# A change to a kernel

A Trainium2 kernel in raw Bass. Each change is traced through the code before it is run; then its result is given, and at the end why.

## The inputs

From the reference program:

~~~python
D_MODEL = 1024
BATCH = 1
SEQ = 1024
DEPTH = 1
GRID_W = 64
CTX_LEN = 256
EPS = 1e-6
GLA_HEADS = 4
GLA_DK = D_MODEL // 16
GLA_DV = D_MODEL // 8
GLA_QK = GLA_HEADS * GLA_DK
GLA_V = GLA_HEADS * GLA_DV
GLA_RANK = 16
GLA_TAU = 16.0
GLA_CHUNK = 16
GDN_HEADS = 4
GDN_DK = D_MODEL // 8
GDN_DV = D_MODEL // 8
GDN_QK = GDN_HEADS * GDN_DK
GDN_V = GDN_HEADS * GDN_DV
GDN_CONV_DIM = 2 * GDN_QK + GDN_V
CONV_W = 3
GDN_CHUNK = 64
D_MIX = GLA_V + GDN_V
D_FF = 4 * D_MODEL
PROJ_WIDTHS = (GLA_QK, GLA_QK, GLA_V, GLA_V, GLA_RANK, GDN_CONV_DIM, GDN_V, 2 * GDN_HEADS, 2 * GDN_HEADS)
PROJ_DIM = GLA_QK * 2 + GLA_V * 2 + GLA_RANK + GDN_CONV_DIM + GDN_V + 4 * GDN_HEADS
kernel_name = "hybrid_gla_gdn_prefix_dit"
_drawn_inputs = setup_inputs
def setup_inputs(seed: int = 0) -> dict:
    key = jax.random.key(seed)
    ks = jax.random.split(key, 20)
    f32 = jnp.float32
    def nrm(k, shape, scale):
        return jax.random.normal(k, shape, f32) * scale
    x = nrm(ks[0], (BATCH, SEQ, D_MODEL), 1.0)
    c = nrm(ks[1], (BATCH, D_MODEL), 1.0)
    ctx = nrm(ks[2], (BATCH, CTX_LEN, D_MODEL), 1.0)
    c_ctx = nrm(ks[3], (D_MODEL,), 1.0)
    w_ada = nrm(ks[4], (DEPTH, D_MODEL, 6 * D_MODEL), 0.5 * D_MODEL ** -0.5)
    b_ada = nrm(ks[5], (DEPTH, 6 * D_MODEL), 0.01)
    norm1_g = 1.0 + nrm(ks[6], (DEPTH, D_MODEL), 0.02)
    norm2_g = 1.0 + nrm(ks[7], (DEPTH, D_MODEL), 0.02)
    w_in = nrm(ks[8], (DEPTH, D_MODEL, PROJ_DIM), D_MODEL ** -0.5)
    gla_w_lr = nrm(ks[9], (DEPTH, 2, GLA_RANK, GLA_QK), GLA_RANK ** -0.5)
    gla_b_lr = nrm(ks[10], (DEPTH, 2, GLA_QK), 0.1)
    gdn_conv_w = nrm(ks[11], (DEPTH, CONV_W, GDN_CONV_DIM), CONV_W ** -0.5)
    gdn_a_log = jnp.log(jax.random.uniform(ks[12], (DEPTH, 2, GDN_HEADS), f32, 1.0, 16.0))
    dt = jnp.exp(jax.random.uniform(ks[13], (DEPTH, 2, GDN_HEADS), f32, math.log(1e-3), math.log(1e-1)))
    gdn_dt_bias = dt + jnp.log(-jnp.expm1(-dt))
    gla_norm_g = 1.0 + nrm(ks[14], (DEPTH, GLA_DV), 0.02)
    gdn_norm_g = 1.0 + nrm(ks[15], (DEPTH, GDN_DV), 0.02)
    w_out = nrm(ks[16], (DEPTH, D_MIX, D_MODEL), D_MIX ** -0.5)
    w_ff1 = nrm(ks[17], (DEPTH, D_MODEL, D_FF), D_MODEL ** -0.5)
    w_ff2 = nrm(ks[18], (DEPTH, D_FF, D_MODEL), D_FF ** -0.5)
    final_norm_g = 1.0 + nrm(ks[19], (D_MODEL,), 0.02)
    return {"x": x, "c": c, "ctx": ctx, "c_ctx": c_ctx, "w_ada": w_ada, "b_ada": b_ada,
            "norm1_g": norm1_g, "norm2_g": norm2_g, "w_in": w_in, "gla_w_lr": gla_w_lr,
            "gla_b_lr": gla_b_lr, "gdn_conv_w": gdn_conv_w, "gdn_a_log": gdn_a_log,
            "gdn_dt_bias": gdn_dt_bias, "gla_norm_g": gla_norm_g, "gdn_norm_g": gdn_norm_g,
            "w_out": w_out, "w_ff1": w_ff1, "w_ff2": w_ff2, "final_norm_g": final_norm_g}
def setup_inputs(seed=0):
    import zlib
    import numpy as np
    out = dict(_drawn_inputs(seed))
    spreads = {}
    factors = {'ctx': 3.652,
     'c_ctx': 5.712,
     'b_ada': 3.335,
     'norm1_g': 7.681,
     'norm2_g': 19.709,
     'gla_b_lr': 8.0,
     'gla_norm_g': 29.598,
     'gdn_norm_g': 29.979,
     'final_norm_g': 8.16}
    for name, (base, spread) in spreads.items():
        noise = np.random.default_rng([zlib.crc32(name.encode()), seed]).standard_normal(out[name].shape)
        drawn = base * np.exp(spread * noise) if base else spread * noise
        out[name] = __import__('jax').numpy.asarray(drawn.astype(out[name].dtype))
    for name, factor in factors.items():
        out[name] = (out[name] * factor).astype(out[name].dtype)
    return out
~~~

## The kernel

This version passes the check below. Parts that the changes do not touch are left out, as marked.

~~~python
from contextlib import ExitStack
import numpy as np
import concourse.bass as bass
from concourse import mybir
F32 = mybir.dt.float32
F32R = mybir.dt.float32r
ALU = mybir.AluOpType
ACT = mybir.ActivationFunctionType
AX = mybir.AxisListType
P = 128
D = 1024
KT = D // P
NLAT, NCTX = 1024, 256
NTOK = NLAT + NCTX
TL, TC = NLAT // P, NCTX // P
NT = TL + TC
C = 64
NH = 4
# ... lines 19 to 33 left out
class Alloc:
    def __init__(self, nc, ctx, tag=""):
        self.nc, self.ctx, self.tag, self.sems = nc, ctx, tag, []
    def sb(self, name, shape, dt=F32):
        return self.ctx.enter_context(self.nc.sbuf_tensor(name, shape, dt))
    def ps(self, name, shape, dt=F32):
        return self.ctx.enter_context(self.nc.psum_tensor(name, shape, dt))
    def sem(self, name):
        if not self.sems:
            self.ctx.callback(self.clear_sems)
        self.sems.append(self.nc.alloc_semaphore(name=self.tag + name))
        return self.sems[-1]
# ... lines 46 to 56 left out
def modulate_phase(nc, A, K, S):
    with ExitStack() as ctx:
# ... lines 59 to 62 left out
        xs = m.sb("xs", [P, NT, D])
        junk = m.sb("square", [P, D])
        wa = m.sb("wa", [P, SLOTS, NEARLY])
        rows = m.sb("rows", [P, P])
        craw = m.sb("craw", [P, 2, KT])
        modrow = m.sb("modrow", [P, 512])
        ss = m.sb("ss", [P, NT])
        var = m.sb("var", [P, NT])
        lnv = m.sb("lnv", [P, NT])
# ... lines 72 to 96 left out
        def _(sp):
# ... lines 98 to 101 left out
            def load_w(k):
                if k >= SLOTS:
                    sp.wait_ge(w_used, k - SLOTS + 1)
                sp.dma_start(wa[:, k % SLOTS], wv[:, k, 0:NEARLY]).then_inc(ld_w[k % SLOTS], 16)
# ... lines 106 to 122 left out
        def _(act):
# ... lines 124 to 127 left out
            def square(t):
                act.wait_ge(ld_x[t], 16)
                if t:
                    act.wait_ge(ss_done, t)
                act.activation(junk[:], xs[:, t], ACT.Square, accum_out=ss[:, t:t + 1]).then_inc(ss_done, 1)
            def rsqrt(s):
                t0, n = segs[s]
                act.wait_ge(var_done, s + 1)
                act.activation(lnv[:, t0:t0 + n], var[:, t0:t0 + n], ACT.Ln).then_inc(ln_done, 1)
                act.wait_ge(ln_done, s + 1)
                act.activation(rstd[:, t0:t0 + n], lnv[:, t0:t0 + n], ACT.Exp, scale=-0.5).then_inc(rstd_done, 1)
# ... lines 139 to 152 left out
        def _(dve):
# ... lines 154 to 163 left out
            def low(u):
                k, s = units[u]
                t0, n = segs[s]
                dve.wait_ge(hi_done, u + 1)
                dve.tensor_tensor(K.hlo[:, k, t0 * P:(t0 + n) * P], hf[:, u % NB, :n * P],
                                  K.hhi[:, k, t0 * P:(t0 + n) * P].bitcast(F32), ALU.subtract).then_inc(lo_dve, 1)
# ... lines 170 to 239 left out
def project_phase(nc, A, K, S):
    with ExitStack() as ctx:
        m = Alloc(nc, ctx, "proj_")
        W = 256
# ... lines 244 to 253 left out
        whi = m.sb("whi", [P, 2, KT, W], F32R)
        wlo = m.sb("wlo", [P, 2, KT, W], F32R)
# ... lines 256 to 365 left out
        def _(pool):
            pool.memset(eps[:], EPS).then_inc(init_done, 1)
            pool.memset(raT[:], 1.0).then_inc(init_done, 1)
            def store_conv(i):
                u, j = conv_tiles[i]
                head = UNITS[u][3] + j
                if kinds[i] != "v":
                    n = n_norm(i)
                    pool.wait_ge(n_done, n + 1)
                    dst = S["k"] if kinds[i] == "k" else S["q"]
# ... lines 376 to 380 left out
                if kinds[i] != "q":
                    dst, head = turned_store(i)
# ... lines 383 to 397 left out
            for u, (kind, _, _, h0) in enumerate(UNITS):
                if kind in ("ka", "qa"):
                    for j in range(2):
                        pool.wait_ge(main_out, out_by[(u, kind, j)])
                        dst = S["ga_k"] if kind == "ka" else S["ga_q"]
# ... lines 403 to 408 left out
            for u, (kind, _, _, h0) in enumerate(UNITS):
                if kind in ("va", "gate"):
                    for t in range(TL if kind == "gate" else NT):
                        pool.wait_ge(main_out, out_by[(u, kind, t)])
                        dst = (S["va"][pos_of(t), :, h0 * P:h0 * P + W] if kind == "va"
# ... lines 414 to 516 left out
        def _(dve):
# ... lines 518 to 600 left out
            for i, (u, kind, j, s) in enumerate(outs):
                if kind == "lr":
                    dve.wait_ge(lr_ln, j + 1)
                    dve.scalar_tensor_tensor(lr_x[:, j % 2], lr_x[:, j % 2], 0.0, lr_e[:],
                                             ALU.min, ALU.subtract).then_inc(lr_done, 1)
# ... lines 606 to 614 left out
                if kind == "gate":
                    late_out((u - NU + 4) * TL + j)
# ... lines 617 to 622 stand in the diff
            pe.wait_ge(init_done, 2)
            def late_columns(g):
# ... lines 625 to 630 left out
                for k in range(KT):
                    q = slice(32 * (k % 4), 32 * (k % 4) + 32)
                    last = pe.matmul(ps_sq[q, 2 * (g % 2), :P], K.csil[:, k, :], w[:, k, :], start=(k < 4), stop=(k >= 4))
                last.then_inc(ar_ready, 1)
            def late_turn(g):
                pe.wait_ge(ar_out, g + 1)
                pe.matmul(ps_sq[:, 1, g:g + 1], arow[:, g % 2], K.sel[:, 8:9], start=True, stop=True).then_inc(sel_done, 1)
# ... lines 638 to 674 left out
            for i, (u, kind, j, s) in enumerate(outs):
# ... lines 676 to 698 left out
                else:
                    t0, n = SEG[s]
                    cs = slice(j * P, (j + 1) * P)
                    for k in range(KT):
                        last = mm3(pe, ps_main[:, i % 3, :n], whi[:, b, k, cs], wlo[:, b, k, cs],
                                   K.hhi[:, k, t0:t0 + n], K.hlo[:, k, t0:t0 + n], k == 0, k == KT - 1)
# ... lines 705 to 711 left out
def mix_phase(nc, A, K, S):
    LAST = LEVELS - 1
# ... lines 714 to 721 stand in the diff
        gcol, egc = m.sb("gcol", [P, 2, NT, NH]), m.sb("egc", [P, 2, NT, NH])
# ... lines 723 to 732 left out
        xs, xt, ys, tt = (m.sb("gdn_" + n, [P, 2, NH, C]) for n in ("xs", "xt", "ys", "tt"))
# ... lines 734 to 738 left out
        bs = m.sb("bs", [P, 3, 2, P])
# ... lines 740 to 751 stand in the diff
        ld_kc, ld_qc = two("ld_kc"), two("ld_qc")
# ... lines 753 to 756 left out
        kk_ready, kkb_done, at_done = two("kk_ready"), two("kkb_done"), two("at_done")
        x0m_done, x0t_done, x0_ready, x0_out = two("x0m_done"), two("x0t_done"), two("x0_ready"), two("x0_out")
        y_ready, y_done, pp_ready = two("y_ready"), two("y_done"), two("pp_ready")
        x_done, xt_done = two("x_done"), two("xt_done")
        bv_done, kd_done, qd_done = m.sem("bv_done"), m.sem("kd_done"), m.sem("qd_done")
        ks_ready, qs_done, r_done, tr_ready = m.sem("ks_ready"), m.sem("qs_done"), m.sem("r_done"), m.sem("tr_ready")
        dl_done, ds_ready, sta_done, st_done = m.sem("dl_done"), m.sem("ds_ready"), two("sta_done"), two("st_done")
        o_ready, o_out = m.sem("o_ready"), two("o_out")
        b_ready, b_out = m.sem("b_ready"), m.sem("b_out")
        sub_done, exp_done, wl_done = m.sem("sub_done"), m.sem("exp_done"), m.sem("wl_done")
        sc_ready, acc_step, acc_done = two("sc_ready"), m.sem("acc_step"), two("acc_done")
        kin_sub, kin_exp, kin_done = m.sem("kin_sub"), m.sem("kin_exp"), m.sem("kin_done")
        kt_ready, kt_out = m.sem("kt_ready"), m.sem("kt_out")
        gs_ready, gs_out, scan = two("gs_ready"), two("gs_out"), m.sem("gla_scan")
# ... lines 771 to 796 left out
        def _(sp):
# ... lines 798 to 803 stand in the diff
                if lat(s):
# ... lines 805 to 810 left out
            def decays(s):
# ... lines 812 to 817 left out
                for kind, dst in ((0, ebc), (1, bbc)):
                    for d in R2:
                        r = d * NT * NH + pos(d, s) * NH
                        for c in R2:
                            sp.dma_start(dst[half(c), d], S["row"][kind, r:r + NH, half(c)].partition_broadcast(C)).then_inc(ld_rows, 16)
# ... lines 823 to 862 left out
            def step(p, r):
                if p is not None:
# ... lines 865 to 874 left out
                    if lat(p):
                        sp.wait_ge(qin_done, p - TC + 1)
# ... lines 877 to 882 stand in the diff
        def _(pool):
            pool.memset(st[:], 0.0).then_inc(init_done, 1)
            def differ(s):
                pool.wait_ge(ld_rows, 128 * (s + 1))
                for d in R2:
                    pool.tensor_tensor(ebc[:, d], ebc[:, d], gcol[:, d, pos(d, s)].unsqueeze(2).broadcast_to([P, NH, C]),
                                       ALU.subtract).then_inc(diff_done, 1)
            def weigh(s):
                pool.wait_ge(e_done, s + 1)
                pool.tensor_tensor(bbc[:], ebc[:], bbc[:], ALU.mult).then_inc(eb_done, 1)
                if lat(s):
                    pool.wait_ge(eb_done, s + 1)
                    for d in R2:
                        pool.tensor_tensor(ebc[:, d], ebc[:, d], inc_m[:, d].unsqueeze(1).broadcast_to([P, NH, C]),
                                           ALU.mult).then_inc(em_done, 1)
            def scale_tokens(s):
                pool.wait_ge(ld_vt, 64 * (s + 1))
                pool.tensor_tensor(vtn[:], vtn[:], smn[:, :, s, 1].unsqueeze(3).broadcast_to([P, 2, NH, P]),
                                   ALU.mult).then_inc(bv_done, 1)
                pool.wait_ge(ld_kt, 64 * (s + 1))
                pool.tensor_tensor(ktn[:], ktn[:], smn[:, :, s, 2].unsqueeze(3).broadcast_to([P, 2, NH, P]),
                                   ALU.mult).then_inc(kd_done, 1)
            def scale_queries(s):
# ... lines 906 to 908 left out
                pool.tensor_tensor(qc[s % 2][:], qc[s % 2][:], egb[:], ALU.mult).then_inc(qd_done, 1)
            def decay_state(s, n):
# ... lines 911 to 913 left out
                for d in R2:
                    pool.tensor_tensor(st[:, d], st[:, d], aB[:, part(d, n), d, pos(d, s)].unsqueeze(2).broadcast_to([P, NH, P]),
                                       ALU.mult).then_inc(sta_done[d], 1)
# ... lines 917 to 962 left out
        def _(act):
# ... lines 964 to 1013 left out
            def keys_out(s):
                act.wait_ge(kt_ready, s + 1)
                act.activation(kint[:].rearrange("p z a n -> p (z a n)"), pg[1][:], ACT.Copy).then_inc(kt_out, 1)
            def states_out(s, c):
                act.wait_ge(gs_ready[c], s + 1)
                act.activation(K.ga_st[:, 2 * s + c].rearrange("p z a n -> p (z a n)"), pg[1 - c][:],
                               ACT.Copy).then_inc(gs_out[c], 1)
            def linear_out(s):
                act.wait_ge(og_ready, s - TC + 1)
# ... lines 1023 to 1028 stand in the diff
                if p is not None:
                    cumulate(p)
# ... lines 1031 to 1055 left out
        def _(dve):
            dve.tensor_copy(sm[:, :, :, 1], K.beta[:]).then_inc(sm_dve, 1)
            dve.wait_ge(sm_act, 4)
            dve.scalar_tensor_tensor(sm[:, :, :, 0], egc[:], -1.0, K.beta[:], ALU.mult, ALU.mult).then_inc(sm_dve, 1)
# ... lines 1060 to 1069 left out
            def system(s):
                dve.wait_ge(eb_done, s + 1)
                for d in R2:
                    dve.wait_ge(kk_ready[d], s + 1)
                    dve.tensor_tensor(kkb[:, d], cells(pd[d]), bbc[:, d], ALU.mult).then_inc(kkb_done[d], 1)
                    if lat(s):
                        dve.wait_ge(em_done, 2 * (s - TC + 1))
                        dve.tensor_tensor(att[s % 2][:, d], cells(pd[d], 1), ebc[:, d], ALU.mult).then_inc(at_done[d], 1)
            def first_inverse(s):
                for d in R2:
                    dve.wait_ge(kkb_done[d], s + 1)
                    dve.tensor_tensor(xt[:, d], kkb[:, d], lev_m[:, 1 - d, 0].unsqueeze(1).broadcast_to([P, NH, C]),
                                      ALU.mult).then_inc(x0m_done[d], 1)
                for d in R2:
                    dve.wait_ge(x0m_done[d], s + 1)
                    dve.tensor_tensor(xt[:, d], eye[:].unsqueeze(1).broadcast_to([P, NH, C]), xt[:, d],
                                      ALU.subtract).then_inc(x0t_done[d], 1)
            def level_mask(s, lev):
                for d in R2:
                    dve.wait_ge(y_ready[d], LAST * s + lev)
                    dve.tensor_tensor(ys[:, d], cells(pd[d]), lev_m[:, d, lev].unsqueeze(1).broadcast_to([P, NH, C]),
                                      ALU.mult).then_inc(y_done[d], 1)
            def level_add(s, lev):
                for d in R2:
                    dve.wait_ge(pp_ready[d], LAST * s + lev)
                    if lev < LAST:
# ... lines 1096 to 1101 stand in the diff
                for h in range(NH):
                    dve.scalar_tensor_tensor(rr[:, h], pr[0][:, head(h)], smn[:, n, s, 0, h:h + 1], vtn[:, n, h],
                                             ALU.mult, ALU.add).then_inc(r_done, 1)
            def state(s, n):
                dve.wait_ge(ds_ready, 2 * s + n + 1)
                for d in R2:
                    dve.wait_ge(sta_done[d], 2 * s + n + 1)
                    dve.tensor_tensor(st[:, d], st[:, d], bank(pr[d]), ALU.add).then_inc(st_done[d], 1)
            def outputs(s):
                if s - TC >= TL // 2:
                    dve.wait_ge(o_ready, s - TC + 1)
                    for d in R2:
                        o = K.xo[:, pos(d, s) - TC, V_A:]
                        dve.tensor_tensor(o, o, po[d][:], ALU.add).then_inc(o_out[d], 1)
            def differ_keys(s):
                dve.wait_ge(b_out, 2 * (s + 1))
                after(dve, kt_ready, s)
                dve.tensor_tensor(kin[:].rearrange("p z a (c j) -> p z (a c) j", j=C),
                                  view(bs, 256 + C - 1, [[256 - C + 1, 2], [C, 4], [0, C]]),
                                  bs[:, 1:3].rearrange("p z a (c j) -> p z (a c) j", j=C), ALU.subtract).then_inc(kin_sub, 1)
# ... lines 1122 to 1152 left out
            def advance(s):
                for c in R2:
# ... lines 1155 to 1160 left out
                    for a in R2:
                        dve.scalar_tensor_tensor(K.ga_st[:, to, 0, a], K.ga_st[:, to - 1, 0, a], K.ga_a[:, to, 0, a:a + 1],
                                                 K.ga_st[:, to, 0, a], ALU.mult, ALU.add).then_inc(scan, 1)
            def step(p, r):
# ... lines 1165 to 1171 left out
                    residual(r, 1)
                if p is not None:
# ... lines 1174 to 1179 stand in the diff
                    if lat(p):
                        for lev in range(3):
# ... lines 1182 to 1205 left out
        def _(pe):
            pe.wait_ge(ld_mask, 16 * N_MASK)
            la = lambda d: K.gdn_la[:, d].rearrange("p t h -> p (t h)")
            for x, mask in enumerate((tri, trix)):
                for d in R2:
                    pe.matmul(pg[0][:, 80 * x + 40 * d:80 * x + 40 * d + 40], mask[:, d], la(d), start=True, stop=True)
            for c in R2:
# ... lines 1213 to 1222 stand in the diff
                pe.wait_ge(ld_kc[b], 32 * (s // 2 + 1))
                if lat(s):
# ... lines 1225 to 1246 left out
            def level_y(s, lev):
                for d in R2:
# ... lines 1249 to 1253 left out
                    for h in range(NH):
                        for c in R2:
                            last = pe.matmul(pd[d][half(c), cell(h)], kkb[half(c), d, h], xs[half(c), d, h], start=True, stop=True)
# ... lines 1257 to 1267 left out
                    last.then_inc(pp_ready[d], 1)
# ... lines 1269 to 1274 stand in the diff
                        last = pe.matmul(pr[0][half(c), head(h)], kc[s % 2][:, d, h, half(c)], st[:, d, h], start=True, stop=True)
                last.then_inc(ks_ready, 1)
            def query(s, n):
# ... lines 1278 to 1280 left out
                for h in range(NH):
                    for d in R2:
                        c = part(d, n)
                        last = pe.matmul(po[d][half(c), head(h)], qc[s % 2][:, d, h, half(c)], st[:, d, h], start=(h == 0),
# ... lines 1285 to 1425 left out
            steps(step)
# ... lines 1427 to 1451 stand in the diff
        t_ready, hi_done, lo_done = m.sem("mt_ready"), m.sem("mhi_done"), m.sem("mlo_done")
# ... lines 1453 to 1457 left out
            return TL - 1 - t
# ... lines 1459 to 1466 stand in the diff
                sp.dma_start(qs[:, t % 2], S["qin"][tile(t)]).then_inc(ld_qs[t % 2], 16)
# ... lines 1468 to 1470 left out
                sp.dma_start(gates[:, t % 2], S["gate"][tile(t)]).then_inc(ld_gates[t % 2], 16)
# ... lines 1472 to 1491 stand in the diff
            gate(2)
# ... lines 1493 to 1506 left out
        @block.gpsimd
# ... lines 1508 to 1536 stand in the diff
                    act.wait_ge(ss_done, t)
                act.activation(sq[:], K.xo[:, tile(t)], ACT.Square).then_inc(sq_done, 1)
            def rsqrt(t):
                act.wait_ge(var_done, t + 1)
                act.activation(lnv[:], var[:], ACT.Ln).then_inc(ln_done, 1)
                act.wait_ge(ln_done, t + 1)
                if t:
                    act.wait_ge(y_done, t)
                act.activation(rs[:], lnv[:], ACT.Exp, scale=-0.5).then_inc(rs_done, 1)
            def high(t):
                for i in range(2):
# ... lines 1548 to 1550 left out
                    act.activation(yhi[:, t % 2, 4 * i:4 * i + 4].rearrange("p k n -> p (k n)"), ps_t[:, i],
                                   ACT.Copy).then_inc(hi_done, 1)
            def square_x1(t):
# ... lines 1554 to 1580 stand in the diff
                if t:
                    square_x1(t - 1)
                if t + 2 < TL:
                    rsqrt(t + 2)
# ... lines 1585 to 1587 left out
            act.activation(K.x1_ln[:, 2:], K.x1_var[:, 2:], ACT.Ln).then_inc(xln_done, 1)
            act.wait_ge(xln_done, 1)
            act.activation(K.x1_rs[:, 2:], K.x1_ln[:, 2:], ACT.Exp, scale=-0.5).then_inc(xrs_done, 1)
# ... lines 1591 to 1600 stand in the diff
                dve.wait_ge(ld_xs[t % 2], 16 * (t // 2 + 1))
                dve.tensor_tensor(K.xo[:, tile(t), cs], xs[:, t % 2, cs], ps_p[:, i], ALU.add).then_inc(K.x1_done, 1)
            def add_states(t):
                dve.wait_ge(inter_ready, t + 1)
                for x in range(2):
                    o = K.xo[:, tile(t), 0:V_A].rearrange("p (a x n) -> p a x n", a=2, x=2)[:, :, x]
                    dve.tensor_tensor(o, o, ps_o[:, t % 2, x, 0:2 * P].rearrange("p (a n) -> p a n", a=2),
                                      ALU.add).then_inc(o_done, 1)
            def variance(t):
                dve.wait_ge(sq_done, t + 1)
                dve.tensor_reduce(ss[:], sq[:].rearrange("p (h n) -> p h n", n=P), AX.X, ALU.add).then_inc(ss_done, 1)
                dve.wait_ge(ss_done, t + 1)
                dve.tensor_scalar(var[:], ss[:], 1.0 / P, EPS, ALU.mult, ALU.add).then_inc(var_done, 1)
            def scale(t):
# ... lines 1615 to 1617 left out
                dve.tensor_tensor(o, o, rs[:].unsqueeze(2).broadcast_to([P, 8, P]), ALU.mult).then_inc(y_done, 1)
            def low(t):
                for i in range(2):
                    dve.wait_ge(hi_done, 2 * t + i + 1)
                    hi = yhi[:, t % 2, 4 * i:4 * i + 4].rearrange("p k n -> p (k n)")
                    dve.tensor_tensor(ylo[:, t % 2, 4 * i:4 * i + 4].rearrange("p k n -> p (k n)"), ps_t[:, i], hi.bitcast(F32),
                                      ALU.subtract).then_inc(lo_done, 1)
            def advance(to, done):
                if done:
                    dve.wait_ge(scan, done)
                for a in range(2):
                    dve.scalar_tensor_tensor(K.ga_st[:, to, 1, a], K.ga_st[:, to + 1, 1, a], K.ga_a[:, to, 1, a:a + 1],
                                             K.ga_st[:, to, 1, a], ALU.mult, ALU.add).then_inc(scan, 1)
# ... lines 1631 to 1634 left out
            def normalise():
                dve.wait_ge(xss_done, TL - 2)
                dve.tensor_scalar(K.x1_var[:, 2:], K.x1_ss[:, 2:], 1.0 / D, EPS, ALU.mult, ALU.add).then_inc(xvar_done, 1)
                dve.wait_ge(xrs_done, 1)
                for t in range(TL - 2):
# ... lines 1640 to 1642 left out
                    dve.tensor_scalar(x, x, K.x1_rs[:, tile(t):tile(t) + 1], None, ALU.mult).then_inc(xn_done, 1)
            for i in range(2 * TC - 1):
                advance(2 * TC - 2 - i, 2 * i)
# ... lines 1646 to 1670 stand in the diff
                if t + 2 < TL:
                    add_states(t + 2)
# ... lines 1673 to 1677 left out
                if t + 1 < TL:
                    low(t + 1)
                if t + 2 < TL:
                    scale(t + 2)
            normalise()
# ... lines 1683 to 1699 stand in the diff
                    cc, toks = 2 * (tile(t) + TC) + c, slice(c * C, (c + 1) * C)
                    for hd in range(NH):
                        a, x = hd // 2, hd % 2
                        r = slice(x * C, (x + 1) * C)
                        for z in range(2):
                            last = pe.matmul(ps_o[toks, t % 2, x, a * P:(a + 1) * P], qs[r, t % 2, z, a, toks],
                                             K.ga_st[r, cc - 1 if z == 0 else cc + 1, z, a], start=(z == 0), stop=(z == 1))
                last.then_inc(inter_ready, 1)
            def turn(t):
# ... lines 1709 to 1711 left out
                for i in range(2):
                    for j in range(4):
# ... lines 1714 to 1721 stand in the diff
            for t in range(TL):
                if t + 2 < TL:
                    inter(t + 2)
                pe.wait_ge(lo_done, 2 * (t + 1))
                for i in range(2):
                    cs = slice(i * 512, (i + 1) * 512)
                    if t:
# ... lines 1729 to 1736 stand in the diff
                    if i == 0 and t + 1 < TL:
                        turn(t + 1)
def mlp_phase(nc, A, K, S, out):
# ... lines 1740 to 1757 left out
    with ExitStack() as ctx:
# ... lines 1759 to 1792 left out
        sc2 = m.sb("sc2", [P, KT])
# ... lines 1794 to 1799 left out
        sc_done, var_done, ln_done, rstd_done, xn_done, t_ready = sems("sc_done var_done ln_done rstd_done xn_done t_ready")
# ... lines 1801 to 1810 left out
        ld_gain, w_gated, z_done, gss_done, gsum_done, gvar_done, gln_done, grstd_done, y_done = sems(
# ... lines 1812 to 1815 left out
        def weight(n):
            p, i = hidden[n]
            raw = w1raw[:, p % 2]
            top, low = slice(0, 4), slice(4, 8)
# ... lines 1820 to 1935 left out
        def _(act):
            act.preload_act_table_set("natural_log_exp_and_others")
            def rsqrt():
                act.wait_ge(var_done, 1)
                act.activation(K.x1_ln[:, 0:2], K.x1_var[:, 0:2], ACT.Ln).then_inc(ln_done, 1)
                act.wait_ge(ln_done, 1)
                act.activation(K.x1_rs[:, 0:2], K.x1_ln[:, 0:2], ACT.Exp, scale=-0.5).then_inc(rstd_done, 1)
# ... lines 1943 to 2131 left out
                final_rsqrt(t)
        @block.vector
# ... lines 2134 to 2140 stand in the diff
                dve.wait_ge(t_ready, u + 1)
                dve.tensor_scalar(bf[:, block_of(k, s), k % 4], ps[:, 4 + u % 4], sc2[:, k:k + 1], K.mod[:, 24 + k, 0:1],
                                  ALU.mult, ALU.add).then_inc(hf_dve, 1)
            def low_piece(i, k):
# ... lines 2145 to 2147 left out
                dve.tensor_tensor(xl[i][:, k], x, xh[i][:, k].bitcast(F32), ALU.subtract).then_inc(xk_lo, 1)
            def sum_piece(k):
# ... lines 2150 to 2153 left out
                dve.tensor_tensor(t3[:, k], bf[:, B22, k], bf[:, B12, k], ALU.subtract).then_inc(t_k, 1)
            def sum_x(out, a, b, op):
                dve.tensor_tensor(flat(out), flat(a), flat(b), op).then_inc(t_dve, 1)
            def low_x(i):
                dve.wait_ge(x_hi, x_order.index(i) + 1)
                dve.tensor_tensor(flat(xl[i][:]), flat(source[i]), flat(xh[i][:]).bitcast(F32), ALU.subtract).then_inc(x_lo, 1)
            def low_w1(n):
                p, i = hidden[n]
                dve.wait_ge(w_hi, n + 1)
                dve.tensor_tensor(w1r_lo[:, i], weight(n), w1r_hi[:, i].bitcast(F32), ALU.subtract).then_inc(w_lo, 1)
            def hidden_sums(p):
# ... lines 2165 to 2167 left out
                dve.tensor_tensor(h[4], h[0], h[1], ALU.subtract).then_inc(hs_done, 1)
                dve.wait_ge(hs_done, 4 * p + 2)
                dve.tensor_tensor(h[1], h[5], h[0], ALU.subtract).then_inc(hs_done, 1)
                dve.wait_ge(hs_done, 4 * p + 3)
                dve.tensor_tensor(h[6], h[2], h[1], ALU.subtract).then_inc(hs_done, 1)
# ... lines 2173 to 2429 left out
def masks():
    t = np.arange(P)
    same = t[:, None] // C == t[None, :] // C
    tri = np.stack([same & (t[:, None] <= t[None, :]), same & (t[:, None] >= t[None, :])], 1)
    trix = np.stack([same & (t[:, None] > t[None, :]), same & (t[:, None] < t[None, :])], 1)
    p, f = (t % C)[:, None], np.arange(C)[None, :]
    chunk = np.stack([np.repeat((t // C == c)[:, None], P, 1) for c in range(2)], 1)
# ... lines 2437 to 2445 left out
    sel = np.zeros((P, 9))
# ... lines 2447 to 2450 left out
    return {"k_ident": np.eye(P, dtype=np.float32), "k_sel": f32(sel), "k_tri": f32(tri), "k_trix": f32(trix),
            "k_chunk": f32(chunk), "k_inc": f32(inc), "k_eye": f32(p == f),
# ... lines 2453 to 2455 left out
def hybrid_block(nc, A, out):
    dram = {"k": [NT, P, NH, P], "q": [NT, P, NH, P], "kt": [NT, P, NH, P], "vt": [NT, P, NH, P],
            "ga_k": [NT, P, 2, P], "ga_q": [NT, P, 2, P], "va": [NT, P, V_A], "la": [NT, P, 512],
            "gate": [TL, P, 2 * V_A], "qin": [TL, P, 2, 2, P], "row": [3, 2 * NT * NH, P],
            "x1": [TL, P, D], "hid": [7, FF // (2 * P), P, 512]}
    S = {n: nc.dram_tensor("s_" + n, s, F32, kind=SCRATCH).ap() for n, s in dram.items()}
    K = Kept()
    with ExitStack() as ctx:
# ... lines 2464 to 2478 stand in the diff
            project_phase(nc, A, K, S)
# ... lines 2480 to 2492 stand in the diff
def kernel(**inputs):
# ... lines 2494 to 2497 left out
    arrays["x"] = arrays["x"].reshape(NLAT, D)
    arrays["ctx"] = arrays["ctx"].reshape(NCTX, D)
    for n in ("w_ada", "w_in", "gla_w_lr", "gla_b_lr", "gdn_a_log", "gdn_dt_bias", "w_out", "w_ff1", "w_ff2"):
        arrays[n] = arrays[n].reshape(arrays[n].shape[1:])
    arrays.update(masks())
    A = {n: nc.dram_tensor("in_" + n, a.shape, F32, kind="ExternalInput").ap() for n, a in arrays.items()}
    out = nc.dram_tensor("out", (NLAT, D), F32, kind="ExternalOutput").ap()
# ... lines 2505 to 2509 left out
~~~

## The check

Each version is built for the chip and then run in the instruction-level simulator with its race detector on. The run must end, and the outputs must be finite and agree with the reference within bounds. A version can fail by a data race, a semaphore race, a deadlock, NaN or inf, wrong values, a read of memory that it has not written, or a refusal by the build. The simulator fills memory that was never written with NaN and refuses most reads of bytes that still belong to an earlier tile.

## Change 1, to the kernel above

~~~diff
--- before.py
+++ after.py
@@ -617,6 +617,7 @@
                 if u >= 1 and i + 1 == out_by[u - 1] + 1 and u + 1 < NU:
                     split(u + 1)
             dve.wait_ge(sel_done, NLATE)
+            dve.tensor_copy(K.mod[:, 32:40, 1], K.cols[:, 56:64])
             dve.tensor_tensor(K.mod[:, 16:48, 0], ps_sq[:, 1, :NLATE], K.cols[:, 16:48], ALU.add)
         @block.tensor
         def _(pe):
@@ -714,8 +715,8 @@
     with ExitStack() as ctx:
         m = Alloc(nc, ctx, "mix_")
         R2 = range(2)
-        tri, trix = m.sb("tri", [P, 2, P]), m.sb("trix", [P, 2, P])
-        chunk = m.sb("chunk", [P, 2, P])
+        tri, kint = m.sb("tri", [P, 2, P]), m.sb("kint", [P, 2, 2, P])
+        trix, chunk = kint[:, 0], kint[:, 1]
         lev_m, inc_m = m.sb("lev_m", [P, 2, LEVELS, C]), m.sb("inc_m", [P, 2, C])
         eye, smask = m.sb("eye", [P, C]), m.sb("smask", [P, LEVELS + 1, C])
         sm = m.sb("sm", [P, 2, NT, 3, NH])
@@ -740,12 +741,14 @@
         wl = m.sb("wl", [P, 3, 2, 2, P])
         kin, qin = m.sb("kin", [P, 2, 2, P]), m.sb("qin", [P, 2, 2, P])
         atg = m.sb("atg", [P, NH, C])
-        kint = m.sb("kint", [P, 2, 2, P])
         pd = [m.ps(f"pd{d}", [P, 512]) for d in R2]
         pr = [m.ps(f"pr{d}", [P, 512]) for d in R2]
         po = [m.ps(f"po{d}", [P, 512]) for d in R2]
         pg = [m.ps(f"pg{x}", [P, 512]) for x in R2]
+        gt1, ngain = m.sb("gt1", [P, D]), m.sb("ngain", [P, 2])
         two = lambda name: [m.sem(f"{name}{d}") for d in R2]
+        ld_ngain, ld_wo, wo_scaled = m.sem("ld_ngain"), two("ld_wo"), m.sem("wo_scaled")
+        rows_done, row_out = m.sem("rows_done"), m.sem("mrow_out")
         ld_mask, init_done, g_ready = m.sem("ld_mask"), m.sem("mx_init"), m.sem("g_ready")
         sm_act, sm_dve = m.sem("sm_act"), m.sem("sm_dve")
         rt_ready, rt_out, st_row = m.sem("mrt_ready"), m.sem("mrt_out"), m.sem("st_row")
@@ -798,6 +801,10 @@
             for dst, n in ((tri, "k_tri"), (trix, "k_trix"), (chunk, "k_chunk"), (lev_m, "k_lev"), (inc_m, "k_inc"),
                            (eye, "k_eye"), (smask, "k_smask")):
                 sp.dma_start(dst[:], A[n]).then_inc(ld_mask, 16)
+            def out_weight(k):
+                if k >= 2:
+                    sp.wait_ge(wo_scaled, k - 1)
+                sp.dma_start(K.wraw[:, k], A["w_out"][k * P:(k + 1) * P]).then_inc(ld_wo[k % 2], 16)
             def keys(s):
                 b = s % 2
                 after(sp, ks_ready, 2 * (s - 1))
@@ -877,6 +884,11 @@
                         sp.dma_start(S["qin"][p - TC], qin[:]).then_inc(st_qin, 16)
                     if p + 1 < NT:
                         linear(p + 1)
+                    if p == 0:
+                        for i, n in enumerate(("gla_norm_g", "gdn_norm_g")):
+                            sp.dma_start(ngain[:, i:i + 1], A[n].rearrange("a n -> n a")).then_inc(ld_ngain, 16)
+                    if p < KT:
+                        out_weight(p)
             steps(step)
             sp.wait_ge(st_qin, 16 * TL)
         @block.gpsimd
@@ -1023,6 +1035,10 @@
                 act.activation(K.xo[:, s - TC, 0:V_A], pg[1][:], ACT.Copy).then_inc(og_out, 1)
             act.wait_ge(ld_mask, 16 * N_MASK)
             decay(0)
+            for x in range(4):
+                act.wait_ge(rows_done, x + 1)
+                dst = gt1 if x < 2 else K.gt2
+                act.activation(dst[:, (x % 2) * 512:(x % 2 + 1) * 512], (po + pr)[x][:], ACT.Copy).then_inc(row_out, 1)
             def step(p, r):
                 if r is not None:
                     delta(r, 0)
@@ -1096,6 +1112,13 @@
                         dve.tensor_tensor(xs[:, d], xs[:, d], cells(pd[d]), ALU.subtract).then_inc(x_done[d], 1)
                     dve.tensor_tensor((xt if lev < LAST else tt)[:, d], xt[:, d], cells(pd[d], 1),
                                       ALU.subtract).then_inc(xt_done[d], 1)
+            def scale_weight(k):
+                dve.wait_ge(ld_wo[k % 2], 16 * (k // 2 + 1))
+                if k == 0:
+                    dve.wait_ge(ld_ngain, 32)
+                    dve.wait_ge(row_out, 2)
+                w = K.wraw[:, k]
+                dve.scalar_tensor_tensor(w, w, ngain[:, k // NH:k // NH + 1], gt1[:], ALU.mult, ALU.mult).then_inc(wo_scaled, 1)
             def residual(s, n):
                 dve.wait_ge(ks_ready, 2 * s + n + 1)
                 dve.wait_ge(bv_done, s + 1)
@@ -1174,6 +1197,8 @@
                     differ_keys(p)
                     level_mask(p, 1)
                 if r is not None:
+                    if 2 <= r + 1 < KT + 2:
+                        scale_weight(r - 1)
                     state(r, 1)
                 if p is not None:
                     level_add(p, 1)
@@ -1213,10 +1238,20 @@
                 last = pe.matmul(pg[0][:, 160 + 80 * c:240 + 80 * c], chunk[:, c],
                                  K.gdn_la[:].rearrange("p d t h -> p (d t h)"), start=True, stop=True)
             last.then_inc(g_ready, 1)
+            def rows(x):
+                for i in range(4):
+                    c = (16 if x < 2 else 40) + 4 * (x % 2) + i
+                    last = pe.matmul((po + pr)[x][:, i * P:(i + 1) * P], K.mod[:, c, 0:1].broadcast_to([P, P]), K.ident[:],
+                                     start=True, stop=True)
+                last.then_inc(rows_done, 1)
+            rows(0)
+            rows(1)
             pe.wait_ge(sm_act, 4)
             for x, cols in enumerate((gcol, K.beta, egc)):
                 last = pe.transpose(pg[1][:80, x * P:(x + 1) * P], cols[:].rearrange("p d t h -> p (d t h)"), K.ident[:])
             last.then_inc(rt_ready, 1)
+            rows(2)
+            rows(3)
             pe.wait_ge(init_done, 1)
             def system(s):
                 b = s % 2
@@ -1269,6 +1304,8 @@
             def predict(s, n):
                 for d in R2:
                     after(pe, st_done[d], 2 * s + n)
+                if s == 0 and n == 0:
+                    pe.wait_ge(row_out, 4)
                 for h in range(NH):
                     for d in R2:
                         c = part(d, n)
@@ -1427,25 +1464,19 @@
 def merge_phase(nc, A, K, S):
     with ExitStack() as ctx:
         m = Alloc(nc, ctx, "merge_")
-        NW = 3
-        wraw = m.sb("wraw", [P, NW, D])
+        wraw = K.wraw
         whi, wlo = m.sb("wohi", [P, KT, D], F32R), m.sb("wolo", [P, KT, D], F32R)
-        gt1 = m.sb("gt1", [P, D])
-        gcol = m.sb("ngain", [P, 2])
         qs = m.sb("qs", [P, 2, 2, 2, P])
         gates = m.sb("gates", [P, 2, D])
-        xs = m.sb("mxs", [P, 2, D])
+        xs, sq_x1 = wraw[:, 0:2], wraw[:, 2:4]
         sq = m.sb("msq", [P, D])
-        ss, var, lnv, rs = (m.sb(n, [P, 8]) for n in ("mss", "mvar", "mlnv", "mrs"))
+        ss, var, lnv, rs = (K.spare[:, 32 + 8 * i:40 + 8 * i] for i in range(4))
         yhi, ylo = m.sb("yhi", [P, 2, KT, P], F32R), m.sb("ylo", [P, 2, KT, P], F32R)
         ps_o = m.ps("mps_o", [P, 2, 2, 512])
         ps_t = m.ps("mps_t", [P, 2, 512])
         ps_p = m.ps("mps_p", [P, 2, 512])
-        row_bank = [ps_p[:, 0], ps_p[:, 1], ps_o[:, 1, 0], ps_o[:, 1, 1]]
-        ld_wo, ld_gain = [m.sem(f"ld_wo{b}") for b in range(NW)], m.sem("ld_gain")
         ld_qs, ld_gates, ld_xs = ([m.sem(f"{n}{b}") for b in range(2)] for n in ("ld_qs", "ld_gates", "ld_xs"))
-        rows_done, row_out = m.sem("rows_done"), m.sem("mrow_out")
-        wo_scaled, wo_hi, wo_lo = m.sem("wo_scaled"), m.sem("wo_hi"), m.sem("wo_lo")
+        wo_hi, wo_lo_pool, wo_lo_dve = m.sem("wo_hi"), m.sem("wo_lo_pool"), m.sem("wo_lo_dve")
         inter_ready, o_done, sq_done, ss_done = m.sem("inter_ready"), m.sem("mo_done"), m.sem("msq_done"), m.sem("mss_done")
         var_done, ln_done, rs_done = m.sem("mvar_done"), m.sem("mln_done"), m.sem("mrs_done")
         gated, y_done = m.sem("gated"), m.sem("my_done")
@@ -1459,8 +1490,6 @@
         block = ctx.enter_context(nc.Block())
         @block.sync
         def _(sp):
-            for i, n in enumerate(("gla_norm_g", "gdn_norm_g")):
-                sp.dma_start(gcol[:, i:i + 1], A[n].rearrange("a n -> n a")).then_inc(ld_gain, 16)
             def states_query(t):
                 if t >= 2:
                     sp.wait_ge(inter_ready, t - 1)
@@ -1472,20 +1501,15 @@
             def load_x(t):
                 if t >= 2:
                     sp.wait_ge(K.x1_done, 2 * (t - 1))
+                elif t == 0:
+                    sp.wait_ge(wo_lo_dve, 1)
+                else:
+                    sp.wait_ge(wo_lo_pool, 1)
                 sp.dma_start(xs[:, t % 2], A["x"][tile(t) * P:(tile(t) + 1) * P]).then_inc(ld_xs[t % 2], 16)
-            def load_w(k):
-                if k >= NW:
-                    sp.wait_ge(wo_lo, k - NW + 1)
-                sp.dma_start(wraw[:, k % NW], A["w_out"][k * P:(k + 1) * P]).then_inc(ld_wo[k % NW], 16)
             states_query(0)
-            load_w(0)
             gate(0)
             states_query(1)
-            load_w(1)
-            load_w(2)
             gate(1)
-            for k in range(NW, KT):
-                load_w(k)
             load_x(0)
             load_x(1)
             states_query(2)
@@ -1508,29 +1532,23 @@
         def _(pool):
             def low_w(k):
                 pool.wait_ge(wo_hi, k + 1)
-                pool.tensor_tensor(wlo[:, k], wraw[:, k % NW], whi[:, k].bitcast(F32), ALU.subtract).then_inc(wo_lo, 1)
+                pool.tensor_tensor(wlo[:, k], wraw[:, k], whi[:, k].bitcast(F32), ALU.subtract).then_inc(wo_lo_pool, 1)
             def gate(t):
                 pool.wait_ge(ld_gates[t % 2], 16 * (t // 2 + 1))
                 pool.wait_ge(sq_done, t + 1)
                 pool.tensor_tensor(K.xo[:, tile(t)], K.xo[:, tile(t)], gates[:, t % 2], ALU.mult).then_inc(gated, 1)
-            low_w(0)
             low_w(1)
-            low_w(2)
             gate(0)
             low_w(3)
-            low_w(4)
             low_w(5)
             gate(1)
-            low_w(6)
-            low_w(7)
             for t in range(2, TL):
                 gate(t)
         @block.scalar
         def _(act):
             act.preload_act_table_set("natural_log_exp_and_others")
             def high_w(k):
-                act.wait_ge(wo_scaled, k + 1)
-                act.activation(whi[:, k], wraw[:, k % NW], ACT.Copy).then_inc(wo_hi, 1)
+                act.activation(whi[:, k], wraw[:, k], ACT.Copy).then_inc(wo_hi, 1)
             def square(t):
                 act.wait_ge(o_done, 2 * (t + 1))
                 if t:
@@ -1554,27 +1572,23 @@
                 act.wait_ge(K.x1_done, 2 * (t + 1))
                 if t:
                     act.wait_ge(xss_done, t)
+                else:
+                    act.wait_ge(wo_lo_dve, 2)
+                    act.wait_ge(wo_lo_pool, 2)
                 act.activation(sq_x1[:, t % 2], K.xo[:, tile(t)], ACT.Square,
                                accum_out=K.x1_ss[:, tile(t):tile(t) + 1]).then_inc(xss_done, 1)
-            sq_x1 = wraw
-            for r in range(4):
-                act.wait_ge(rows_done, r + 1)
-                dst = gt1 if r < 2 else K.gt2
-                act.activation(dst[:, (r % 2) * 512:(r % 2 + 1) * 512], row_bank[r], ACT.Copy).then_inc(row_out, 1)
-            high_w(0)
+            for k in range(3):
+                high_w(k)
             square(0)
-            high_w(1)
-            high_w(2)
+            high_w(3)
             rsqrt(0)
-            high_w(3)
-            square(1)
             high_w(4)
             high_w(5)
-            rsqrt(1)
+            square(1)
             high_w(6)
             high_w(7)
+            rsqrt(1)
             high(0)
-            act.wait_ge(wo_lo, KT)
             for t in range(TL):
                 if t + 2 < TL:
                     square(t + 2)
@@ -1591,10 +1605,9 @@
             square_x1(TL - 1)
         @block.vector
         def _(dve):
-            def scale_w(k):
-                dve.wait_ge(ld_wo[k % NW], 16 * (k // NW + 1))
-                w = wraw[:, k % NW]
-                dve.scalar_tensor_tensor(w, w, gcol[:, k // NH:k // NH + 1], gt1[:], ALU.mult, ALU.mult).then_inc(wo_scaled, 1)
+            def low_w(k):
+                dve.wait_ge(wo_hi, k + 1)
+                dve.tensor_tensor(wlo[:, k], wraw[:, k], whi[:, k].bitcast(F32), ALU.subtract).then_inc(wo_lo_dve, 1)
             def output(t, i):
                 cs = slice(i * 512, (i + 1) * 512)
                 dve.wait_ge(p_ready, 2 * t + i + 1)
@@ -1646,25 +1659,20 @@
             dve.wait_ge(scan, CTX_SCANS - 1)
             dve.tensor_copy(K.ga_st[:, 2 * NT, 1], K.ga_st[:, 0, 1]).then_inc(scan, 1)
             states(0)
-            dve.wait_ge(ld_gain, 32)
-            dve.wait_ge(row_out, 2)
-            scale_w(0)
+            low_w(0)
             add_states(0)
             states(1)
-            scale_w(1)
+            low_w(2)
             variance(0)
-            scale_w(2)
             add_states(1)
-            scale_w(3)
             scale(0)
-            scale_w(4)
+            low_w(4)
             variance(1)
+            low_w(6)
+            low(0)
+            low_w(7)
             states(2)
-            scale_w(5)
-            scale_w(6)
             scale(1)
-            scale_w(7)
-            low(0)
             for t in range(TL):
                 if t:
                     output(t - 1, 1)
@@ -1683,17 +1691,9 @@
             output(TL - 1, 1)
         @block.tensor
         def _(pe):
-            def rows(r):
-                for i in range(4):
-                    c = (16 if r < 2 else 40) + 4 * (r % 2) + i
-                    last = pe.matmul(row_bank[r][:, i * P:(i + 1) * P], K.mod[:, c, 0:1].broadcast_to([P, P]), K.ident[:],
-                                     start=True, stop=True)
-                last.then_inc(rows_done, 1)
             def inter(t):
                 pe.wait_ge(scan, CTX_SCANS + 2 * (2 * NT - 1 - 2 * (tile(t) + TC)))
                 pe.wait_ge(ld_qs[t % 2], 16 * (t // 2 + 1))
-                if t == 1:
-                    pe.wait_ge(row_out, 4)
                 if t >= 2:
                     pe.wait_ge(o_done, 2 * (t - 1))
                 for c in range(2):
@@ -1714,8 +1714,6 @@
                         last = pe.transpose(ps_t[:, i, j * P:(j + 1) * P],
                                             K.xo[:, tile(t), (4 * i + j) * P:(4 * i + j + 1) * P], K.ident[:])
                     last.then_inc(t_ready, 1)
-            for r in range(4):
-                rows(r)
             inter(0)
             inter(1)
             turn(0)
@@ -1729,8 +1727,10 @@
                         pe.wait_ge(K.x1_done, 2 * (t - 1) + i + 1)
                     for k in range(KT):
                         if t == 0 and i == 0:
-                            pe.wait_ge(row_out, 2)
-                            pe.wait_ge(wo_lo, k + 1)
+                            if k in (1, 3, 5):
+                                pe.wait_ge(wo_lo_pool, (k + 1) // 2)
+                            else:
+                                pe.wait_ge(wo_lo_dve, (0, 2, 4, 6, 7).index(k) + 1)
                         last = mm3(pe, ps_p[:, i], yhi[:, t % 2, k], ylo[:, t % 2, k], whi[:, k, cs], wlo[:, k, cs],
                                    k == 0, k == KT - 1)
                     last.then_inc(p_ready, 1)
@@ -2134,7 +2134,7 @@
         def _(dve):
             dve.tensor_scalar(sc2[:], K.mod[:, 32:40, 0], 1.0, None, ALU.add).then_inc(sc_done, 1)
             dve.wait_ge(sc_done, 1)
-            dve.tensor_tensor(sc2[:], sc2[:], K.cols[:, 56:64], ALU.mult).then_inc(sc_done, 1)
+            dve.tensor_tensor(sc2[:], sc2[:], K.mod[:, 32:40, 1], ALU.mult).then_inc(sc_done, 1)
             dve.tensor_scalar(K.x1_var[:, 0:2], K.x1_ss[:, 0:2], 1.0 / D, EPS, ALU.mult, ALU.add).then_inc(var_done, 1)
             def shift(u):
                 k, s = units[u]
@@ -2464,15 +2464,15 @@
         m = Alloc(nc, ctx)
         K.stored = ctx.enter_context(nc.semaphore("stored"))
         K.ident = m.sb("ident", [P, P])
-        K.ones = m.sb("ones", [P, P])
-        K.cols = m.sb("cols", [P, 100])
         K.mod = m.sb("mod", [P, 48, 2])
-        K.csil = m.sb("csil", [P, KT, 32])
-        K.sel = m.sb("sel", [P, 9])
         K.gdn_la = m.sb("gdn_la", [P, 2, NT, NH])
         K.beta = m.sb("beta", [P, 2, NT, NH])
         with ExitStack() as ctx_h:
             mh = Alloc(nc, ctx_h)
+            K.ones = mh.sb("ones", [P, P])
+            K.cols = mh.sb("cols", [P, 100])
+            K.csil = mh.sb("csil", [P, KT, 32])
+            K.sel = mh.sb("sel", [P, 9])
             K.hhi = mh.sb("hhi", [P, KT, NTOK], F32R)
             K.hlo = mh.sb("hlo", [P, KT, NTOK], F32R)
             modulate_phase(nc, A, K, S)
@@ -2480,13 +2480,15 @@
         K.gt2 = m.sb("gt2", [P, D])
         K.x1_done = ctx.enter_context(nc.semaphore("x1_done"))
         K.x1_saved = [ctx.enter_context(nc.semaphore(f"x1_saved{h}")) for h in range(3)]
-        K.x1_ss, K.x1_var, K.x1_ln, K.x1_rs = (m.sb(n, [P, TL]) for n in ("x1_ss", "x1_var", "x1_ln", "x1_rs"))
+        K.spare = K.gdn_la[:].rearrange("p d t h -> p (d t h)")
+        K.x1_ss, K.x1_var, K.x1_ln, K.x1_rs = (K.spare[:, TL * i:TL * (i + 1)] for i in range(4))
         K.ctx_xo = ExitStack()
         K.xo = Alloc(nc, K.ctx_xo).sb("xo", [P, TL, D])
         with ExitStack() as ctx_s:
             ms = Alloc(nc, ctx_s)
             K.ga_st = ms.sb("ga_st", [P, 2 * NT + 1, 2, 2, P])
             K.ga_a = ms.sb("ga_a", [P, 2 * NT, 2, 2])
+            K.wraw = ms.sb("wraw", [P, KT, D])
             mix_phase(nc, A, K, S)
             merge_phase(nc, A, K, S)
         mlp_phase(nc, A, K, S, out)
~~~

### Trace

**Step 1. Hunks in order.**
- Project, DVE: adds a copy of `K.cols[:, 56:64]` into `K.mod[:, 32:40, 1]`.
- Mix buffers: `trix` and `chunk` become halves of `kint`. Adds `gt1`, `ngain` and the semaphores `ld_ngain`, `ld_wo`, `wo_scaled`, `rows_done`, `row_out`.
- Mix SP: `out_weight(k)`, plus the gain loads at p = 0.
- Mix ACT: four row copies from `po`, `pr` into `gt1`, `K.gt2`.
- Mix DVE: `scale_weight`, called for r = 1..8.
- Mix PE: `rows(0..3)`, and a wait `row_out` 4 in the first `predict`.
- Merge: `wraw = K.wraw`; `xs` and `sq_x1` lie inside it; `ss, var, lnv, rs` lie in `K.spare`. `wo_lo` splits into a Pool and a DVE semaphore. The weight loads, scaling and rows go.
- MLP: reads the gain from `K.mod[:, 32:40, 1]`.
- Top level: `ones, cols, csil, sel` move to `mh`; the `x1_*` columns lie in `gdn_la`; `K.wraw` is added.

**Step 2. The gain copy.** `K.cols` now dies when `ctx_h` closes, after `project_phase`. The copy sits in that phase, so the source is alive. Destination plane 1 and the following add's plane 0 are different words. The MLP reads it three phases later under the new name. Left-out lines could still name `K.ones`, `K.cols`, `K.csil` or `K.sel` in later phases; the printed later lines do not.

**Step 3. `trix` and `chunk` inside `kint`.** Can `keys_out(0)` overwrite a mask before PE reads it? It does `act.wait_ge(kt_ready, s + 1)`, and `kt_ready` comes from PE work after the mask matmuls. The Trainium skill, on TensorE, says MATMULs start and complete in program order, so that increment covers them. PE waits `16 * N_MASK` before reading. Each half has shape [128, 2, 128], as before. Uses in lines 1285 to 1425 are not visible.

**Step 4. Row broadcasts in PSUM.** Banks: x = 0, 1 to `po[0]`, `po[1]`; x = 2, 3 to `pr[0]`, `pr[1]`. Each output is four 128-column matmuls, 512 fp32, one full bank. `K.mod` columns are 16..23 and 40..47, finished at the end of the project phase.
ACT waits `rows_done` x+1 before copy x, while PE by then writes another bank. Who rewrites these banks first? `predict(0, 0)` waits `row_out` 4 before writing `pr[0]`; the printed `po` writer is `query`. The `pr[1]` state product feeds `ds_ready`, which needs the residual. Whether a left-out step-0 line uses `pr` or `po` earlier cannot be seen.
Cycle? PE waits only `sm_act` 4 between `rows(1)` and `rows(2)`. DVE also waits `sm_act` 4 at its start, before the systems. The lines that raise it are left out. `decay(0)`, printed ahead of the copies, does not depend on `row_out`, and PE does not wait for `row_out` until `predict`. No printed cycle arises.

**Step 5. Weight loads and scaling in mix.** SP at the end of step p issues `out_weight(p)`, p = 0..7. With k ≥ 2 it waits `wo_scaled` ≥ k-1. For k = 2 that is weight 0 scaled, so DMA 0 on `ld_wo[0]` had reached 16. Only one DMA is in flight per semaphore, which is what the DMA page asks for. DVE waits 16·(k//2+1): k = 0 gives 16, k = 5 gives 48, k = 7 gives 64; each semaphore gets four DMAs.
`scale_weight(r - 1)` runs for r = 1..8, hence k = 0..7, all eight. k = 0 also waits `ld_ngain` 32, the full count of two DMAs, and `row_out` 2, both halves of `gt1`. Later k follow on the same engine.

**Step 6. Could SP block DVE?** The pairing in `steps` is not printed; `predict` and `system` suggest r = p-1. At p = 2 SP waits `wo_scaled` 1, from DVE at r = 1, the same step, before `state(1, 1)`. DVE there needs `keys(2)` and earlier loads, which SP issued ahead of `out_weight(2)`, and weight 0, issued at p = 0. At p = 7 SP waits for 6, weight 5 at r = 6, loaded at p = 5. After r = 8 DVE has needed weight 7, issued at p = 7. The chain only points backwards.

**Step 7. Space, merge phase, bytes per partition.** `ident` 512, `mod` 384, `gdn_la` 320, `beta` 320: 1536. `gt2` 4096, `xo` 32768, `ga_st` 43008, `ga_a` 320, `wraw` 32768: 112960. `whi` and `wlo` 65536, `qs` 4096, `gates` 8192, `sq` 4096, `yhi` and `ylo` 16384: 98304. Total 212800. The Trainium skill's SBUF page puts usable space at about 208 KiB, so next to nothing remains. The eight small columns moved into `spare` would have cost 256. It fits, narrowly. The mix total cannot be formed from the printed lines; it gains about 36 KiB less about 4.

**Step 8. `spare`.** It has 2·10·4 = 80 floats. `x1_*` take 0..31 and `ss, var, lnv, rs` 32..63. `gdn_la` is read only in the printed mix code, before merge. It stays allocated through the MLP. Columns do not overlap.

**Step 9. Merge reuse of `wraw`.** `load_x(0)` overwrites slot 0 after `wo_lo_dve` 1, that is `low_w(0)`, which itself waited `wo_hi` 1, so both readers are done. `load_x(1)` waits `wo_lo_pool` 1, Pool's first, k = 1. `square_x1(0)` waits DVE 2 (k = 2) and Pool 2 (k = 3), covering slots 2 and 3. DVE order 0, 2, 4, 6, 7 matches PE's index tuple; Pool order 1, 3, 5 gives 1, 2, 3. All eight are covered. `high_w` has no wait; the scaling ended in the previous phase, ordered by the same phase end that hands over `K.xo`.

**Step 10. Merge order, run by hand.** ACT: `high_w` 0–2, then `square(0)` needs `add_states(0)`, after DVE `low_w(0)` with `wo_hi` 1. DVE `low_w(2)` needs 3, met. `rsqrt(0)` needs `variance(0)`, met. `square(1)` needs `add_states(1)`, ahead of `scale(0)`. DVE `low_w(4)` needs `wo_hi` 5, ahead of `square(1)`. `variance(1)` then allows `rsqrt(1)`; `low_w(6)` needs 7, issued before it.
`low(0)` now stands before `scale(1)`: it needs `high(0)`, behind `rsqrt(1)`, which waits `y_done` 1 from `scale(0)`, and PE's `turn(0)`, which stands ahead of `inter(2)`. So `states(2)` coming later blocks nothing. Pool `low_w(5)` needs `wo_hi` 6, issued before `square(1)`. SP `states_query(2)` stands behind `load_x(1)`, whose Pool wait is met at once. PE's removed `row_out` waits guarded banks that rows no longer use.

**Step 11. Operands.** DVE reads `ngain` as a [128, 1] scalar; all inputs start at partition 0. Pool touches SBUF only. ACT reads PSUM as fp32.

**Step 12. Weighing.** No fault follows from the printed lines. The riskiest new access is the row copy out of `pr[0]` against the first `predict`, closed by `pe.wait_ge(row_out, 4)`. Residual risk lies in the unprinted mix space total, early `pr`/`po` users and leftover uses of the moved constants. The forecast is a pass.

Verdict before the run: it passes the check (chance of passing: 83 in 100).

### Result

The version passed the check. It also gave the right result on a Trainium2 chip.

## Why change 1 passed

A near version read memory that it had not written, or went out of bounds:

~~~text
RuntimeError: Attempt to read data for sbuf tensor cols (id: 11) accessed memory that's potentially conflicting with
  - gt2 (line 38, 
~~~

From that version to this one:

~~~diff
--- before.py
+++ after.py
@@ -618,4 +618,5 @@
                     split(u + 1)
             dve.wait_ge(sel_done, NLATE)
+            dve.tensor_copy(K.mod[:, 32:40, 1], K.cols[:, 56:64])
             dve.tensor_tensor(K.mod[:, 16:48, 0], ps_sq[:, 1, :NLATE], K.cols[:, 16:48], ALU.add)
         @block.tensor
@@ -2134,5 +2135,5 @@
             dve.tensor_scalar(sc2[:], K.mod[:, 32:40, 0], 1.0, None, ALU.add).then_inc(sc_done, 1)
             dve.wait_ge(sc_done, 1)
-            dve.tensor_tensor(sc2[:], sc2[:], K.cols[:, 56:64], ALU.mult).then_inc(sc_done, 1)
+            dve.tensor_tensor(sc2[:], sc2[:], K.mod[:, 32:40, 1], ALU.mult).then_inc(sc_done, 1)
             dve.tensor_scalar(K.x1_var[:, 0:2], K.x1_ss[:, 0:2], 1.0 / D, EPS, ALU.mult, ALU.add).then_inc(var_done, 1)
             def shift(u):
~~~

The change moves `K.cols` from the whole-kernel allocator to `mh`, whose buffers are freed when `ctx_h` closes after `project_phase`. `K.gt2` is allocated right after that, and the mix phase now writes it, by the ACT row copies that raise `row_out`. The MLP phase still needs the 8 gain columns `K.cols[:, 56:64]` for `sc2`.

Two lines keep this right. `dve.tensor_copy(K.mod[:, 32:40, 1], K.cols[:, 56:64])` runs in the project phase, while `cols` is alive, and `sc2` is then multiplied by `K.mod[:, 32:40, 1]`. `K.mod` stays with the outer allocator, and the following add writes plane 0 only, so the saved plane 1 survives.

The near version lacks exactly these two lines. Its MLP read `K.cols` after the free, and the message says so: a read of `cols` touched memory that conflicts with `gt2`. The deciding rule, that bytes handed to a later tensor and written by it may not be read under the old name, comes from the check and the message. In the kernel before the change `cols` belonged to `m` and lived to the end, which protected the same read. A chip run of the near version: not run; by the code, the MLP would take whatever then lay in those bytes as its gain.

The trace in hindsight. The forecast was right. Step 2 decided it: it saw that `K.cols` dies with `ctx_h`, that the copy comes before that, and that the MLP reads the new name. The closing step named the row copy from `pr[0]` as the riskiest access, while the near run broke on the `cols` lifetime. The merge total of step 7 recounts to 112960 + 98304 + 1536 = 212800. Steps 2, 3, 4 and 7 left doubts on left-out lines: other uses of the moved constants and masks, early users of `po` and `pr`, and the mix space total. The pass settles these for the check, and the right result on the chip agrees. Step 6 rested on a guessed pairing of p and r.

To carry over. When a change moves a buffer into a shorter-lived allocator, look for every later phase that still reads it by name, and check that what is needed was copied to a living buffer before the scope closes.
